# A change to a kernel

A Trainium2 kernel in Tile. Each change is traced through the code before it is run; then its result is given, and at the end why.

## The inputs

From the reference program:

~~~python
D_MODEL = 1024
BATCH = 1
SEQ = 2048
DEPTH = 2
N_MIXERS = 4
CONV_WIDTH = 3
CONV_DIM = D_MODEL
DIL_WINDOWS = (128, 512, 2048)
DIL_RATES = (1, 4, 16)
DIL_HEADS = 8
DIL_HEAD_DIM = D_MODEL // DIL_HEADS
DIL_DIM = DIL_HEADS * DIL_HEAD_DIM
SWA_HALF = 128
SWA_Q_HEADS = 16
SWA_KV_HEADS = 4
SWA_HEAD_DIM = 64
SWA_DIM = SWA_Q_HEADS * SWA_HEAD_DIM
DIFF_HEADS = 8
DIFF_HEAD_DIM = D_MODEL // (2 * DIFF_HEADS)
DIFF_DIM = DIFF_HEADS * 2 * DIFF_HEAD_DIM
Q_BLOCK = 128
ROPE_THETA = 10000.0
NORM_EPS = 1e-6
SUBLN_EPS = 1e-5
NEG_INF = -1e30
kernel_name = "hybrid_interleaved_bidir_encoder"
_drawn_inputs = setup_inputs
def setup_inputs(seed: int = 0) -> dict:
    key = jax.random.key(seed)
    ks = iter(jax.random.split(key, 32))
    nrm = lambda shape, s: jax.random.normal(next(ks), shape, jnp.float32) * s
    D = D_MODEL
    nA, nB, nC, nD = (_layers_of_type(t) for t in range(N_MIXERS))
    G = len(DIL_RATES)
    swa_in = 2 * SWA_DIM + 2 * SWA_KV_HEADS * SWA_HEAD_DIM
    return dict(
        x=nrm((BATCH, SEQ, D), 1.0),
        c=nrm((BATCH, D), 1.0),
        norm_g=1.0 + nrm((DEPTH, D), 0.02),
        w_mod=nrm((DEPTH, D, 3 * D), 0.5 * D ** -0.5),
        b_mod=nrm((DEPTH, 3 * D), 0.02),
        conv_w_in=nrm((nA, D, 4 * CONV_DIM), D ** -0.5),
        conv_k=nrm((nA, CONV_WIDTH, CONV_DIM), CONV_WIDTH ** -0.5),
        conv_w_out=nrm((nA, CONV_DIM, D), CONV_DIM ** -0.5),
        dil_w_in=nrm((nB, D, (2 * G + 2) * DIL_DIM), D ** -0.5),
        dil_w_out=nrm((nB, DIL_DIM, D), DIL_DIM ** -0.5),
        swa_w_in=nrm((nC, D, swa_in), D ** -0.5),
        swa_sink=nrm((nC, SWA_Q_HEADS), 1.0),
        swa_w_out=nrm((nC, SWA_DIM, D), SWA_DIM ** -0.5),
        diff_w_in=nrm((nD, D, 4 * DIFF_DIM), D ** -0.5),
        diff_lambda=nrm((nD, 4, DIFF_HEAD_DIM), 0.1),
        diff_subln_g=1.0 + nrm((nD, 2 * DIFF_HEAD_DIM), 0.02),
        diff_w_out=nrm((nD, DIFF_DIM, D), DIFF_DIM ** -0.5),
        final_g=1.0 + nrm((D,), 0.02),
    )
def setup_inputs(seed=0):
    import zlib
    import numpy as np
    out = dict(_drawn_inputs(seed))
    spreads = {}
    factors = {'norm_g': 5.216, 'final_g': 2.87}
    for name, (base, spread) in spreads.items():
        noise = np.random.default_rng([zlib.crc32(name.encode()), seed]).standard_normal(out[name].shape)
        drawn = base * np.exp(spread * noise) if base else spread * noise
        out[name] = __import__('jax').numpy.asarray(drawn.astype(out[name].dtype))
    for name, factor in factors.items():
        out[name] = (out[name] * factor).astype(out[name].dtype)
    return out
~~~

## The kernel

This version passes the check below. Parts that the changes do not touch are left out, as marked.

~~~python
import concourse.bass as bass
import concourse.tile as tile
from concourse import mybir
from concourse.masks import make_identity
F32 = mybir.dt.float32
F32R = mybir.dt.float32r
AF = mybir.ActivationFunctionType
ALU = mybir.AluOpType
AX = mybir.AxisListType
PSUM = bass.MemoryType.PSUM
DRAM = bass.MemoryType.DRAM
P = 128
S = 2048
D = 1024
KT = D // P
CH = 512
NCH = S // CH
NH = 8
NG = 3
RATES = (1, 4, 16)
EPS = 1e-6
SCALE = 128.0 ** -0.5
C_C, C_G, C_FG, C_B, C_K, C_END = 0, 8, 24, 32, 80, 104
def build(tc, nc, a):
    V, SC, G, PE, SY = nc.vector, nc.scalar, nc.gpsimd, nc.tensor, nc.sync
    const = tc.alloc_tile_pool(name="const", bufs=1)
    dram = tc.alloc_tile_pool(name="dram", bufs=1, space=DRAM)
    x1_d = [dram.tile([P, KT, CH], F32, name=f"x1_d{c}") for c in range(NCH)]
    q_d = [[dram.tile([P, S], F32, name=f"q_d{h}_{g}") for g in range(NG)] for h in range(NH)]
    k_d = [[dram.tile([P, S], F32, name=f"k_d{h}_{g}") for g in range(NG)] for h in range(NH)]
    z_d = [dram.tile([P, S], F32, name=f"z_d{h}") for h in range(NH)]
    v_d = [dram.tile([S, P], F32, name=f"v_d{h}") for h in range(NH)]
    y_d = [dram.tile([P, S], F32, name=f"y_d{h}") for h in range(NH)]
    st_d = [dram.tile([2, NG, S], F32, name=f"st_d{h}") for h in range(NH)]
    al_d = [dram.tile([NG, S], F32, name=f"al_d{h}") for h in range(NH)]
    sm = const.tile([P, C_END], F32, name="sm")
    SY.dma_start(out=sm, in_=a["small"])
    ident = const.tile([P, P], F32, name="ident")
    make_identity(nc, ident)
    ones = const.tile([P, P], F32, name="ones")
    V.memset(ones, 1.0)
    sc = const.tile([P, KT], F32, name="sc")
    SC.activation(out=sc, in_=sm[:, C_C:C_C + KT], func=AF.Silu)
    mod = const.tile([P, 48], F32, name="mod")
    amul = const.tile([P, 2 * KT], F32, name="amul")
    tl = const.tile([P, KT], F32, name="tl")
    ps_mm = tc.alloc_tile_pool(name="ps_mm", bufs=7, space=PSUM)
    ps_s = tc.alloc_tile_pool(name="ps_s", bufs=1, space=PSUM)
    def mod_cols(pool, layer, j0, bufs, kb):
        n = 4 * P
        acc = pool.tile([P, n], F32, name="macc", bufs=1)
        for k0 in range(0, KT, kb):
            w = pool.tile([P, kb, n], F32, name="mw", bufs=bufs)
            SY.dma_start(out=w, in_=a["w_mod"][layer, k0 * P:(k0 + kb) * P, j0 * P:j0 * P + n]
                         .rearrange("(k p) n -> p k n", p=P))
            for i in range(kb):
                kt = k0 + i
                if kt == 0:
                    V.tensor_scalar(out=acc, in0=w[:, i, :], scalar1=sc[:, 0:1], scalar2=None, op0=ALU.mult)
                else:
                    V.scalar_tensor_tensor(out=acc, in0=w[:, i, :], scalar=sc[:, kt:kt + 1], in1=acc,
                                           op0=ALU.mult, op1=ALU.add)
        col = layer * 24 + j0
        ps = ps_mm.tile([P, CH], F32, name="mm")
        for j in range(4):
            PE.transpose(out=ps[:, j * P:(j + 1) * P], in_=acc[:, j * P:(j + 1) * P], identity=ident)
        V.tensor_reduce(out=mod[:, col:col + 4], in_=ps.rearrange("p (j k) -> p j k", k=P),
                        op=ALU.add, axis=AX.X)
        V.tensor_tensor(out=mod[:, col:col + 4], in0=mod[:, col:col + 4],
                        in1=sm[:, C_B + col:C_B + col + 4], op=ALU.add)
        if 8 <= j0 < 16:
            o = layer * KT + j0 - 8
            V.scalar_tensor_tensor(out=amul[:, o:o + 4], in0=mod[:, col:col + 4], scalar=1.0,
                                   in1=sm[:, C_G + o:C_G + o + 4], op0=ALU.add, op1=ALU.mult)
    def load_w(w, raws, src, j0=0, ncol=None):
        ncol = ncol or src.shape[-1]
        n = 1024 // src.shape[-1]
        for k0 in range(0, KT, n):
            raw = raws.tile([P, n, src.shape[-1]], F32, name="wraw", bufs=2)
            sl = slice(k0, k0 + n)
            cl = slice(j0, j0 + src.shape[-1])
            SY.dma_start(out=raw, in_=src[:, sl, :])
            SC.copy(out=w[:, 0, sl, cl], in_=raw)
            G.tensor_tensor(out=w[:, 1, sl, cl], in0=raw, in1=w[:, 0, sl, cl].bitcast(F32), op=ALU.subtract)
    def load_pair(wpool, s0, s1=None):
        w = wpool.tile([P, 2, KT, 2 * P], F32R, name="w", bufs=2)
        load_w(w, wpool, s0)
        if s1 is not None:
            load_w(w, wpool, s1, P)
        return w
    def gemm(ps, lhs, rhs, kts=range(KT), start=True, stop=True):
        n = len(kts)
        for i, kt in enumerate(kts):
            for j, (l, r) in enumerate(((0, 0), (0, 1), (1, 0))):
                PE.matmul(ps, lhs(l, kt), rhs(r, kt), start=start and i == 0 and j == 0,
                          stop=stop and i == n - 1 and j == 2)
    def w_of(w, j=0):
        return lambda l, kt: w[:, l, kt, j * P:(j + 1) * P]
    def h_of(slot, lo=0, n=None):
        hi = lo + (n or slot.shape[-1])
        return lambda r, kt: slot[:, r, kt, lo:hi]
    def split(hi, lo, src):
        SC.copy(out=hi, in_=src)
        V.tensor_tensor(out=lo, in0=src, in1=hi.bitcast(F32), op=ALU.subtract)
    def rstd_pe(pool, xs, n):
        ps = ps_s.tile([P, CH], F32, name="ss")
        for kt, x in enumerate(xs):
            sq = pool.tile([P, CH], F32, name="sq", bufs=2)[:, 0:n]
            SC.activation(out=sq, in_=x, func=AF.Square)
            PE.matmul(ps[:, 0:n], ones, sq, start=kt == 0, stop=kt == KT - 1)
        return rstd_ps(pool, ps, n)
    def rstd_of(pool, acc, n):
        ps = ps_s.tile([P, CH], F32, name="ss")
        PE.matmul(ps[:, 0:n], ones, acc[:, 0:n], start=True, stop=True)
        return rstd_ps(pool, ps, n)
    def rstd_ps(pool, ps, n):
        var = pool.tile([P, CH], F32, name="var", bufs=1)[:, 0:n]
        r = pool.tile([P, CH], F32, name="rstd", bufs=1)[:, 0:n]
        V.tensor_scalar(out=var, in0=ps[:, 0:n], scalar1=1.0 / D, scalar2=EPS, op0=ALU.mult, op1=ALU.add)
        SC.activation(out=r, in_=var, func=AF.Sqrt)
        V.reciprocal(out=r, in_=r)
        V.scalar_tensor_tensor(out=var, in0=var, scalar=-0.5, in1=r, op0=ALU.mult, op1=ALU.mult)
        V.tensor_tensor(out=var, in0=var, in1=r, op=ALU.mult)
        V.scalar_tensor_tensor(out=r, in0=var, scalar=1.5, in1=r, op0=ALU.add, op1=ALU.mult)
        return r
    class SumSq:
        def __init__(self, pool, n):
            self.pool, self.n = pool, n
            self.acc = pool.tile([P, CH], F32, name="acc", bufs=2)[:, 0:n]
            self.first = True
        def add(self, x):
            if self.first:
                SC.activation(out=self.acc, in_=x, func=AF.Square)
                self.first = False
                return
            sq = self.pool.tile([P, CH], F32, name="sq", bufs=1)[:, 0:self.n]
            SC.activation(out=sq, in_=x, func=AF.Square)
            V.tensor_tensor(out=self.acc, in0=self.acc, in1=sq, op=ALU.add)
    def modulate(slot, xs, r, layer):
        for kt in range(KT):
            x = xs[kt]
            o = layer * KT + kt
            am = amul[:, o:o + 1]
            sh = mod[:, layer * 24 + kt:layer * 24 + kt + 1]
            hi, lo = slot[:, 0, kt, :], slot[:, 1, kt, :]
            if kt % 2 == 0:
                V.scalar_tensor_tensor(out=x, in0=x, scalar=am, in1=r, op0=ALU.mult, op1=ALU.mult)
                SC.activation(out=hi, in_=x, func=AF.Identity, bias=sh)
                V.scalar_tensor_tensor(out=lo, in0=x, scalar=sh, in1=hi.bitcast(F32), op0=ALU.add, op1=ALU.subtract)
            else:
                G.tensor_tensor(out=x, in0=x, in1=r, op=ALU.mult)
                V.tensor_scalar(out=x, in0=x, scalar1=am, scalar2=sh, op0=ALU.mult, op1=ALU.add)
                SC.copy(out=hi, in_=x)
                G.tensor_tensor(out=lo, in0=x, in1=hi.bitcast(F32), op=ALU.subtract)
    def load_xs(pool, src, o, n, w=None):
        xs = []
        for kt in range(KT):
            x = pool.tile([P, w or CH], F32, name="xk" if w is None else "xh", bufs=10 if w is None else KT)[:, 0:n]
            SY.dma_start(out=x, in_=src[:, kt, o:o + n])
            xs.append(x)
        return xs
    def norm(pool, slot, xs, layer):
        n = slot.shape[-1]
        s = SumSq(pool, n)
        for x in xs:
            s.add(x)
        modulate(slot, xs, rstd_of(pool, s.acc, n), layer)
    wp = tc.alloc_tile_pool(name="wp", bufs=2, side="right")
    hp = tc.alloc_tile_pool(name="hA", bufs=1, side="right")
    st = tc.alloc_tile_pool(name="st", bufs=1)
    NA = 342
    hA = []
    xs0 = load_xs(st, a["x"], 0, NA)
    r0 = rstd_pe(st, xs0, NA)
    wA = [load_pair(wp, a["w0"][0], a["w0"][1])]
    for j0 in (0, 8, 4, 12):
        mod_cols(st, 0, j0, 3, 2)
    for i in range(3):
        s = hp.tile([P, 2, KT, NA], F32R, name=f"hA{i}")
        if i == 0:
            modulate(s, xs0, r0, 0)
        else:
            xs0 = load_xs(st, a["x"], i * NA, NA)
            modulate(s, xs0, rstd_pe(st, xs0, NA), 0)
        hA.append(s)
    st.release()
    yp = tc.alloc_tile_pool(name="yp", bufs=2)
    bgs = iter([(0, 16), (0, 20), (1, 0), (1, 4), (1, 8), (1, 12), (1, 16), (1, 20)])
    def in_proj(half, hs, ys):
        lp = tc.alloc_tile_pool(name=f"l0{half}", bufs=2)
        T0 = 0 if half == 0 else S // 2
        n_in = [s.shape[-1] for s in hs]
        tot = sum(n_in)
        for e in range(KT):
            t = lp.tile([P, 1028], F32, name="t")
            if half == 0:
                V.memset(t[:, 0:1], 0.0)
                w = wA.pop() if wA else load_pair(wp, a["w0"][4 * e], a["w0"][4 * e + 1])
            else:
                V.tensor_copy(out=t[:, 0:1], in_=tl[:, e:e + 1])
                V.memset(t[:, tot + 1:tot + 2], 0.0)
                w = load_pair(wp, a["w0"][4 * e], a["w0"][4 * e + 1])
            o = 0
            for s, n in zip(hs, n_in):
                pc = ps_mm.tile([P, CH], F32, name="mm")[:, 0:n]
                gemm(pc, w_of(w, 0), h_of(s))
                px = ps_mm.tile([P, CH], F32, name="mm")[:, 0:n]
                gemm(px, w_of(w, 1), h_of(s))
                cg = lp.tile([P, CH], F32, name="cg")[:, 0:n]
                SC.copy(out=cg, in_=pc)
                V.tensor_tensor(out=t[:, 1 + o:1 + o + n], in0=px, in1=cg, op=ALU.mult)
                o += n
            if half == 0:
                V.tensor_copy(out=tl[:, e:e + 1], in_=t[:, S // 2:S // 2 + 1])
            w = load_pair(wp, a["w0"][4 * e + 2], a["w0"][4 * e + 3])
            o = 0
            for s, n in zip(hs, n_in):
                n = min(n, S // 2 - o)
                pz = ps_mm.tile([P, CH], F32, name="mm")[:, 0:n]
                gemm(pz, w_of(w, 0), h_of(s, 0, n))
                pb = ps_mm.tile([P, CH], F32, name="mm")[:, 0:n]
                gemm(pb, w_of(w, 1), h_of(s, 0, n))
                u = lp.tile([P, CH], F32, name="u")[:, 0:n]
                SC.activation(out=u, in_=pz, func=AF.Silu)
                V.tensor_tensor(out=u, in0=pb, in1=u, op=ALU.mult)
                cv = lp.tile([P, CH], F32, name="cv")[:, 0:n]
                kc = [sm[:, C_K + q * KT + e:C_K + q * KT + e + 1] for q in range(3)]
                SC.activation(out=cv, in_=t[:, o:o + n], func=AF.Copy, scale=kc[0])
                V.scalar_tensor_tensor(out=cv, in0=t[:, o + 1:o + 1 + n], scalar=kc[1], in1=cv,
                                       op0=ALU.mult, op1=ALU.add)
                V.scalar_tensor_tensor(out=cv, in0=t[:, o + 2:o + 2 + n], scalar=kc[2], in1=cv,
                                       op0=ALU.mult, op1=ALU.add)
                V.tensor_tensor(out=cv, in0=cv, in1=u, op=ALU.mult)
                for c in range(2):
                    lo, hi = max(o, c * CH), min(o + n, (c + 1) * CH)
                    if lo < hi:
                        sl = slice(lo - c * CH, hi - c * CH)
                        split(ys[c][:, 0, e, sl], ys[c][:, 1, e, sl], cv[:, lo - o:hi - o])
                o += n
            if e % 2:
                mod_cols(lp, *next(bgs), 2, 1)
        lp.release()
    def y_tile():
        return yp.tile([P, 2, KT, CH], F32R, name="y")
    ys = [y_tile(), y_tile()]
    in_proj(0, hA, ys)
    hp.release()
    hp = tc.alloc_tile_pool(name="hB", bufs=2, side="right")
    op = tc.alloc_tile_pool(name="oA", bufs=1)
    hB = []
    for pd in range(KT // 2):
        w = load_pair(wp, a["wo0"][2 * pd], a["wo0"][2 * pd + 1])
        for c in range(2):
            for j in range(2):
                d = 2 * pd + j
                x = op.tile([P, CH], F32, name="xo", bufs=2)
                SY.dma_start(out=x, in_=a["x"][:, d, c * CH:(c + 1) * CH])
                ps = ps_mm.tile([P, CH], F32, name="mm")
                gemm(ps, w_of(w, j), h_of(ys[c]))
                V.scalar_tensor_tensor(out=x, in0=ps, scalar=mod[:, 16 + d:17 + d], in1=x,
                                       op0=ALU.mult, op1=ALU.add)
                SY.dma_start(out=x1_d[c][:, d, :], in_=x)
        if pd < 2:
            s = hp.tile([P, 2, KT, CH], F32R, name="hB")
            norm(op, s, load_xs(op, a["x"], (pd + 2) * CH, CH), 0)
            hB.append(s)
    op.release()
    ys = [y_tile(), y_tile()]
    in_proj(1, hB, ys)
    hp.release()
    hp = tc.alloc_tile_pool(name="hC", bufs=2, side="right")
    op = tc.alloc_tile_pool(name="oB", bufs=1)
    h1 = {}
    for c in (2, 3):
        xs = load_xs(op, a["x"], c * CH, CH)
        ss = SumSq(op, CH)
        for pd in range(KT // 2):
            w = load_pair(wp, a["wo0"][2 * pd], a["wo0"][2 * pd + 1])
            for j in range(2):
                d = 2 * pd + j
                ps = ps_mm.tile([P, CH], F32, name="mm")
                gemm(ps, w_of(w, j), h_of(ys[c - 2]))
                V.scalar_tensor_tensor(out=xs[d], in0=ps, scalar=mod[:, 16 + d:17 + d], in1=xs[d],
                                       op0=ALU.mult, op1=ALU.add)
                SY.dma_start(out=x1_d[c][:, d, :], in_=xs[d])
                ss.add(xs[d])
            if c == 2 and pd in (0, 2):
                cc = pd // 2
                h1[cc] = hp.tile([P, 2, KT, CH], F32R, name="hC")
                for lo in (0, CH // 2):
                    norm(op, h1[cc][:, :, :, lo:lo + CH // 2], load_xs(op, x1_d[cc], lo, CH // 2, CH // 2), 1)
        r = rstd_of(op, ss.acc, CH)
        h1[c] = y_tile()
        modulate(h1[c], xs, r, 1)
    def z_part(w, pr, cs):
        for c in cs:
            for j in range(2):
                ps = ps_mm.tile([P, CH], F32, name="mm")
                gemm(ps, w_of(w, j), h_of(h1[c]))
                zs = op.tile([P, CH], F32, name="xk", bufs=10)
                SC.activation(out=zs, in_=ps, func=AF.Silu)
                SY.dma_start(out=z_d[2 * pr + j][:, c * CH:(c + 1) * CH], in_=zs)
    wz = [load_pair(wp, a["wz"][0], a["wz"][1]), load_pair(wp, a["wz"][2], a["wz"][3])]
    z_part(wz[0], 0, (0, 1, 2))
    z_part(wz[1], 1, (0, 1, 2))
    z_part(wz[0], 0, (3,))
    z_part(wz[1], 1, (3,))
    for pr in (2, 3):
        z_part(load_pair(wp, a["wz"][2 * pr], a["wz"][2 * pr + 1]), pr, range(NCH))
    op.release()
    l1 = tc.alloc_tile_pool(name="l1", bufs=1)
    cos = l1.tile([P, S], F32, name="cos")
    sin = l1.tile([P, S], F32, name="sin")
    SY.dma_start(out=cos, in_=a["cos"])
    SY.dma_start(out=sin, in_=a["sin"])
    l1v = tc.alloc_tile_pool(name="l1v", bufs=1)
    for p in range(NCH):
        w = load_pair(wp, a["wv"][p])
        for c in range(NCH):
            vt = l1v.tile([P, 4, 2 * P], F32, name="vt", bufs=2)
            for tb in range(0, 4, 2):
                ps = ps_mm.tile([P, CH], F32, name="mm")
# ... lines 323 to 330 left out
    l1r = tc.alloc_tile_pool(name="l1r", bufs=2)
    for hd in range(NH):
        for g in range(NG):
# ... lines 334 to 337 left out
            Rs = [l1r.tile([P, S], F32, name=f"R{j}", bufs=1) for j in range(2)]
            for c in (3, 2, 0, 1):
                cs = slice(c * CH, (c + 1) * CH)
                for j in range(2):
                    ps = ps_mm.tile([P, CH], F32, name="mm")
                    gemm(ps, w_of(w, j), h_of(h1[c]))
                    sw = l1r.tile([P, CH], F32, name="sw", bufs=1)
                    SC.copy(out=sw[0:64], in_=ps[64:128])
                    SC.copy(out=sw[64:128], in_=ps[0:64])
                    m1 = l1r.tile([P, CH], F32, name="m1", bufs=1)
                    V.tensor_tensor(out=m1, in0=ps, in1=cos[:, cs], op=ALU.mult)
                    G.tensor_tensor(out=sw, in0=sw, in1=sin[:, cs], op=ALU.mult)
                    V.tensor_tensor(out=Rs[j].rearrange("p (r j) -> p j r", r=r)[:, c * n:(c + 1) * n, :],
                                    in0=m1.rearrange("p (j r) -> p j r", r=r),
                                    in1=sw.rearrange("p (j r) -> p j r", r=r), op=ALU.add)
            SY.dma_start(out=q_d[hd][g], in_=Rs[0])
            SY.dma_start(out=k_d[hd][g], in_=Rs[1])
    l1r.release()
    l1.release()
    yp.release()
    hp.release()
    wp.release()
    ps_s.release()
    ps_mm.release()
    LAG = 38
    UN = 24
    sl2 = tc.alloc_tile_pool(name="sl2", bufs=1)
    qkp = tc.alloc_tile_pool(name="qkp", bufs=2)
    at = tc.alloc_tile_pool(name="at", bufs=2, side="right")
    ps_t = tc.alloc_tile_pool(name="ps_t", bufs=3, space=PSUM)
    ps_o = tc.alloc_tile_pool(name="ps_o", bufs=2, space=PSUM)
    ps_q = tc.alloc_tile_pool(name="ps_q", bufs=3, space=PSUM, side="right")
    mask = at.tile([P, 7 * P], F32, name="mask", bufs=1)
    SY.dma_start(out=mask, in_=a["mask"])
    NB = (16, 4, 1)
    stats, qk, prs, als, vts, zts, Os, po_now, aqs, pts = {}, {}, {}, {}, {}, {}, {}, {}, {}, {}
    def block(g, b):
        res, i = divmod(b, NB[g])
        base = res * (S // RATES[g])
        if g == 2:
            return base, [(base, b)], 6 * P
        last = S // RATES[g] - P
        vi = i if g == 0 else 4 * i + res
        step = 1 if g == 0 else 4
        chunks = [(base + max(0, i * P - 64), vi), (base + min(last, i * P + 64), vi + step)]
        return base + i * P, chunks, (2 if i == 0 else 4 if i == NB[g] - 1 else 0) * P
    def load_qk(hd, g, u):
        if u == 0:
            qk[hd, g] = [qkp.tile([P, S], F32, name=n) for n in ("q", "k")]
            SY.dma_start(out=qk[hd, g][0], in_=q_d[hd][g])
            SY.dma_start(out=qk[hd, g][1], in_=k_d[hd][g])
    def pass1(hd, g, u):
        if u == 0 and g == 0:
            stats[hd] = at.tile([P, NG, 2, 16], F32, name="stat")
        q, k = qk[hd, g]
        stat = stats[hd]
        pq = ps_q.tile([P, 2, 2 * P], F32, name="pq")
        pr = at.tile([P, 2, 2 * P], F32, name="pr", bufs=LAG + 2)
        prs[hd, g, u] = pr
        for j in range(2):
            b = 2 * u + j
            q0, chunks, mcol = block(g, b)
            n = len(chunks) * P
            if n == P or chunks[1][0] - chunks[0][0] == P:
                PE.matmul(pq[:, j, 0:n], q[:, q0:q0 + P], k[:, chunks[0][0]:chunks[0][0] + n], start=True, stop=True)
            else:
                for ci, (kk, _) in enumerate(chunks):
                    PE.matmul(pq[:, j, ci * P:(ci + 1) * P], q[:, q0:q0 + P], k[:, kk:kk + P], start=True, stop=True)
            V.tensor_tensor_reduce(out=pr[:, j, 0:n], in0=pq[:, j, 0:n], in1=mask[:, mcol:mcol + n],
                                   scale=-SCALE, scalar=3.0e38, op0=ALU.add, op1=ALU.min,
                                   accum_out=stat[:, g, 0, b:b + 1])
            SC.activation(out=pr[:, j, 0:n], in_=pr[:, j, 0:n], func=AF.Exp, scale=-1.0,
                          bias=stat[:, g, 0, b:b + 1], accum_out=stat[:, g, 1, b:b + 1])
    def exchange_a(hd):
        stat = stats.pop(hd)
        pst = ps_t.tile([P, 2, 2, P], F32, name="pt").rearrange("p a b q -> p (a b q)")
        PE.transpose(out=pst[0:96, 0:P], in_=stat.rearrange("p g s b -> p (g s b)"), identity=ident)
        sT = at.tile([96, P], F32, name="sT", bufs=1)
        SC.copy(out=sT[0:32].rearrange("p (r a) -> p r a", r=16),
                in_=pst[0:32, 0:P].rearrange("p (a r) -> p r a", r=16))
        SC.copy(out=sT[32:64].rearrange("p (b a) -> p b a", b=4),
                in_=pst[32:64, 0:P].rearrange("p (a b) -> p b a", b=4))
        SC.copy(out=sT[64:96], in_=pst[64:96, 0:P])
        for s_ in range(2):
            SY.dma_start(out=st_d[hd][s_, 0].rearrange("(r i a) -> i r a", r=16, a=8),
                         in_=sT[16 * s_:16 * s_ + 16].rearrange("p (r a) -> p r a", r=16))
            for res in range(4):
                p0 = 32 + 16 * s_ + 4 * res
                SY.dma_start(out=st_d[hd][s_, 1].rearrange("(b r i a) -> r i b a", b=4, r=4, a=32)[res],
                             in_=sT[p0:p0 + 4].rearrange("p (b a) -> p b a", b=4))
            SY.dma_start(out=st_d[hd][s_, 2].rearrange("(r a) -> r a", a=P), in_=sT[64 + 16 * s_:64 + 16 * s_ + 16])
    def exchange_b(hd):
        al = at.tile([P, 2, NG, 16], F32, name="al", bufs=1)
        SY.dma_start(out=al, in_=st_d[hd].rearrange("s g (q t) -> q s g t", t=16))
        nm = at.tile([P, 16], F32, name="nm", bufs=1)
        V.tensor_tensor(out=nm, in0=al[:, 0, 0, :], in1=al[:, 0, 1, :], op=ALU.min)
        V.tensor_tensor(out=nm, in0=nm, in1=al[:, 0, 2, :], op=ALU.min)
        ex = at.tile([P, NG, 16], F32, name="ex", bufs=1)
        for g in range(NG):
            V.tensor_tensor(out=ex[:, g, :], in0=nm, in1=al[:, 0, g, :], op=ALU.subtract)
        SC.activation(out=ex, in_=ex, func=AF.Exp)
        V.tensor_tensor(out=al[:, 1], in0=al[:, 1], in1=ex, op=ALU.mult)
        V.tensor_tensor(out=nm, in0=al[:, 1, 0, :], in1=al[:, 1, 1, :], op=ALU.add)
        V.tensor_tensor(out=nm, in0=nm, in1=al[:, 1, 2, :], op=ALU.add)
        V.reciprocal(out=nm, in_=nm)
        for g in range(NG):
            V.tensor_tensor(out=ex[:, g, :], in0=ex[:, g, :], in1=nm, op=ALU.mult)
        SY.dma_start(out=al_d[hd].rearrange("g (q t) -> q g t", t=16), in_=ex)
    def exchange_c(hd):
        aT = at.tile([16, NG, P], F32, name="aT", bufs=1)
        SY.dma_start(out=aT[:, 0, :].rearrange("p (r a) -> p r a", r=16),
                     in_=al_d[hd][0].rearrange("(r i a) -> i r a", r=16, a=8))
# ... lines 450 to 452 left out
        SY.dma_start(out=aT[:, 2, :], in_=al_d[hd][2].rearrange("(r a) -> r a", a=P))
        aQ = at.tile([16, 2, P], F32, name="aQ", bufs=1)
        V.tensor_copy(out=aQ[:, 0, :].rearrange("p (a r) -> p r a", r=16),
                      in_=aT[:, 0, :].rearrange("p (r a) -> p r a", r=16))
        V.tensor_copy(out=aQ[:, 1, :].rearrange("p (a b) -> p b a", b=4),
                      in_=aT[:, 1, :].rearrange("p (b a) -> p b a", b=4))
        aqs[hd] = (aQ, aT)
    def exchange_d(hd):
        aQ, aT = aqs.pop(hd)
        pa = ps_t.tile([P, 2, 2, P], F32, name="pt").rearrange("p a b q -> p (a b q)")
        for g in range(NG):
            PE.transpose(out=pa[:, 16 * g:16 * g + 16], in_=aQ[:, g, :] if g < 2 else aT[:, 2, :],
                         identity=ident[0:16, 0:16])
        als[hd] = at.tile([P, NG * 16], F32, name="alq")
        V.tensor_copy(out=als[hd], in_=pa[:, 0:48])
    def load_v(hd, g, u):
        if u:
            return
        vt = at.tile([P, 20, P], F32, name="v")
# ... lines 472 to 483 left out
        vts[hd, g] = vt
    def scale(hd, g, u):
        pr, al = prs[hd, g, u], als[hd]
        n = P if g == 2 else 2 * P
        for j in range(2):
            b = 2 * u + j
            eng = G if j == 0 and u % 2 == 0 else V
            eng.tensor_scalar(out=pr[:, j, 0:n], in0=pr[:, j, 0:n], scalar1=al[:, 16 * g + b:16 * g + b + 1],
                              scalar2=None, op0=ALU.mult)
    def flip(hd, g, u):
        pr = prs.pop((hd, g, u))
        pt = ps_t.tile([P, 2, 2, P], F32, name="pt")
# ... lines 496 to 499 left out
        ptS = at.tile([P, 2, 2, P], F32, name="ptS", bufs=3)
# ... lines 501 to 505 left out
    def apply(hd, g, u):
        if u == 0 and g == 0:
            Os[hd] = at.tile([P, S], F32, name="O")
        if u == 0 and g == 2:
            zts[hd] = at.tile([P, S], F32, name="zt", bufs=1)
            SY.dma_start(out=zts[hd], in_=z_d[hd])
        vt, ptS = vts[hd, g], pts.pop((hd, g, u))
        if u % 2 == 0:
            po_now[0] = ps_o.tile([P, 4, P], F32, name="po")
# ... lines 515 to 523 left out
        O = Os[hd]
        src = po.rearrange("p b q -> p (b q)")
        if g == 0:
            SC.copy(out=O[:, b4 * P:(b4 + 4) * P], in_=src)
        else:
            n = 4 // NB[g]
            dst = O.rearrange("p (j r) -> p r j", r=RATES[g])[:, b4 // NB[g]:b4 // NB[g] + n, :]
            V.tensor_tensor(out=dst, in0=src.rearrange("p (r j) -> p r j", r=n), in1=dst, op=ALU.add)
    def finish(hd):
        O, zt = Os.pop(hd), zts.pop(hd)
        for c in range(NCH) if hd == NH - 1 else ():
            cs = slice(c * CH, (c + 1) * CH)
            V.tensor_tensor(out=O[:, cs], in0=O[:, cs], in1=zt[:, cs], op=ALU.mult)
            if c == 0:
                split(y0[:, 0, hd, :], y0[:, 1, hd, :], O[:, cs])
        if hd < NH - 1:
            V.tensor_tensor(out=O[:, 0:CH], in0=O[:, 0:CH], in1=zt[:, 0:CH], op=ALU.mult)
            split(y0[:, 0, hd, :], y0[:, 1, hd, :], O[:, 0:CH])
            G.tensor_tensor(out=O[:, CH:], in0=O[:, CH:], in1=zt[:, CH:], op=ALU.mult)
        G.dma_start(out=y_d[hd], in_=O)
    order = [(hd, g, u) for hd in range(NH) for g in range(NG) for u in range(8)]
    def stream(t):
        for what, lag in ((load_qk, -4), (pass1, 0), (load_v, LAG - 8), (scale, LAG - 3), (flip, LAG), (apply, LAG + 1)):
            if 0 <= t - lag < len(order):
                what(*order[t - lag])
        for what, lag in ((exchange_a, 0), (exchange_b, 4), (exchange_c, 8), (exchange_d, 11), (finish, LAG + 3)):
            k = t - (UN - 1) - lag
            if k >= 0 and k % UN == 0 and k // UN < NH:
                what(k // UN)
    y0 = sl2.tile([P, 2, KT, CH], F32R, name="y0")
    for t in range(-4, len(order)):
        stream(t)
    qkp.release()
    ps_q.release()
    wp = tc.alloc_tile_pool(name="wp2", bufs=3)
    ps_m = tc.alloc_tile_pool(name="ps_m", bufs=3, space=PSUM, side="right")
    def wo1(pool, d, bufs):
        w = pool.tile([P, 2, KT, P], F32R, name="wo", bufs=bufs)
        load_w(w, wp, a["wo1"][d])
        return w
    def load_y(slot, pool, c, kts=range(KT)):
        for kt in kts:
            yt = pool.tile([P, CH], F32, name="yt", bufs=1)
            SY.dma_start(out=yt, in_=y_d[kt][:, c * CH:(c + 1) * CH])
            split(slot[:, 0, kt, :], slot[:, 1, kt, :], yt)
    wos = [wo1(wp, d, 3) for d in range(3)]
    early = []
    for t in range(len(order), len(order) + LAG + 4):
        stream(t)
        d, m = divmod(t - len(order), 4)
        if m == 3 and d < 3:
            ps = ps_m.tile([P, CH], F32, name="mo")
            gemm(ps, w_of(wos[d]), h_of(y0), range(KT - 2), stop=False)
            early.append(ps)
    for kt in (KT - 2, KT - 1):
        for d in range(3):
            gemm(early[d], w_of(wos[d]), h_of(y0), [kt], start=False, stop=kt == KT - 1)
    at.release()
    ps_o.release()
    ps_t.release()
    ps_m2 = tc.alloc_tile_pool(name="ps_m2", bufs=4, space=PSUM)
    ps_s = tc.alloc_tile_pool(name="ps_s2", bufs=1, space=PSUM)
    wp3 = tc.alloc_tile_pool(name="wp3", bufs=5, side="right")
    o1 = tc.alloc_tile_pool(name="o1", bufs=2, side="right")
    for d in range(3, KT):
        wos.append(wo1(wp3, d, 5))
    def out_chunk(c, lo, n, y, pre=()):
        xs = load_xs(o1, x1_d[c], lo, n)
        ss = SumSq(o1, n)
        for d in range(KT):
            if d < len(pre):
                ps = pre[d]
            else:
                ps = ps_m2.tile([P, CH], F32, name="mo2")[:, 0:n]
                gemm(ps, w_of(wos[d]), h_of(y, lo, n))
            V.scalar_tensor_tensor(out=xs[d], in0=ps, scalar=mod[:, 40 + d:41 + d], in1=xs[d],
                                   op0=ALU.mult, op1=ALU.add)
            ss.add(xs[d])
        r = rstd_of(o1, ss.acc, n)
        for d in range(KT):
            V.scalar_tensor_tensor(out=xs[d], in0=xs[d], scalar=sm[:, C_FG + d:C_FG + d + 1],
                                   in1=r, op0=ALU.mult, op1=ALU.mult)
            SY.dma_start(out=a["out"][:, d, c * CH + lo:c * CH + lo + n], in_=xs[d])
    out_chunk(0, 0, CH, y0, early)
    for c in range(1, NCH):
        y = o1.tile([P, 2, KT, CH], F32R, name="y1", bufs=2)
        load_y(y, o1, c)
        for lo, n in ([(0, CH)] if c < NCH - 1 else [(0, CH // 2), (CH // 2, CH // 2)]):
            out_chunk(c, lo, n, y)
    for p_ in (o1, wp3, ps_s, ps_m2, ps_m, wp, sl2, dram, const):
        p_.release()
def kernel(x, c, norm_g, w_mod, b_mod, conv_w_in, conv_k, conv_w_out, dil_w_in, dil_w_out,
           swa_w_in, swa_sink, swa_w_out, diff_w_in, diff_lambda, diff_subln_g, diff_w_out, final_g):
    import numpy as np
    import concourse.bacc as bacc
    from concourse.bass_utils import run_bass_kernel_spmd
    con = np.ascontiguousarray
    x, c, norm_g, w_mod, b_mod = (np.asarray(t) for t in (x, c, norm_g, w_mod, b_mod))
    conv_w_in, conv_k, conv_w_out = (np.asarray(t) for t in (conv_w_in, conv_k, conv_w_out))
    dil_w_in, dil_w_out, final_g = (np.asarray(t) for t in (dil_w_in, dil_w_out, final_g))
    def tiles(w, n=P):
        return con(w.reshape(KT, P, -1, n).transpose(2, 1, 0, 3))
    arrays = {}
    arrays["x"] = con(x[0].reshape(S, KT, P).transpose(2, 1, 0))
    cols = np.concatenate([c.reshape(-1, P), norm_g.reshape(-1, P), final_g.reshape(-1, P),
                           b_mod.reshape(-1, P), conv_k.reshape(-1, P)], axis=0)
    arrays["small"] = con(cols.T)
    arrays["w_mod"] = con(w_mod)
    wi = tiles(conv_w_in[0]).reshape(4, KT, P, KT, P)
    arrays["w0"] = con(wi[[1, 2, 3, 0]].transpose(1, 0, 2, 3, 4)).reshape(4 * KT, P, KT, P)
    arrays["wo0"] = tiles(conv_w_out[0])
    wd = tiles(dil_w_in[0])
    wq = wd[0:24].reshape(NG, NH, P, KT, P)
    wk = wd[24:48].reshape(NG, NH, P, KT, P)
    arrays["wqk"] = con(np.stack([wq, wk], axis=2).transpose(1, 0, 2, 3, 4, 5)).reshape(48, P, KT, P)
    arrays["wv"] = tiles(con(dil_w_in[0][:, 6144:7168]), 2 * P)
    arrays["wz"] = con(wd[56:64])
    arrays["wo1"] = tiles(dil_w_out[0])
    inv = (10000.0 ** (-np.arange(0, P, 2, dtype=np.float64) / P)).astype(np.float32)
    ang = np.arange(S, dtype=np.float32)[:, None] * inv[None, :]
    cs, sn = np.cos(ang).T, np.sin(ang).T
    arrays["cos"] = con(np.concatenate([cs, cs], axis=0))
    arrays["sin"] = con(np.concatenate([-sn, sn], axis=0))
    qi = np.arange(P)[:, None]
    ki = np.arange(P)[None, :]
    band = lambda off: np.where(np.abs(ki + off - qi) <= 64, 0.0, -1e30).astype(np.float32)
    left, right, mid = band(-64), band(64), band(0)
    first = np.where(ki < 64, mid, np.float32(-1e30))
    last = np.where(ki >= 64, mid, np.float32(-1e30))
    arrays["mask"] = con(np.concatenate([left, right, first, right, left, last, mid], axis=1))
    nc = bacc.Bacc("TRN2", target_bir_lowering=False, num_devices=1)
    aps = {}
    for n, v in arrays.items():
        aps[n] = nc.dram_tensor(f"in_{n}", v.shape, F32, kind="ExternalInput").ap()
    aps["out"] = nc.dram_tensor("out", (P, KT, S), F32, kind="ExternalOutput").ap()
    with tile.TileContext(nc) as tc:
        build(tc, nc, aps)
    r = run_bass_kernel_spmd(nc, [{f"in_{n}": v for n, v in arrays.items()}], core_ids=[0])
    out = np.asarray(r.results[0]["out"]).reshape(P, KT, S)
    return con(out.transpose(2, 1, 0)).reshape(1, S, D)
~~~

## The check

Each version is built for the chip and then run in the instruction-level simulator with its race detector on. The run must end, and the outputs must be finite and agree with the reference within bounds. A version can fail by a data race, a semaphore race, a deadlock, NaN or inf, wrong values, a read of memory that it has not written, or a refusal by the build. The simulator fills memory that was never written with NaN and refuses most reads of bytes that still belong to an earlier tile. Tile gives a tile its slot at its first write; tiles of one tag take their slots in the order in which the code first writes them, while other ready work may be reordered; a deadlock over slots is found when the kernel is built.

## Change 1, to the kernel above

~~~diff
--- before.py
+++ after.py
@@ -46,34 +46,43 @@
     tl = const.tile([P, KT], F32, name="tl")
     ps_mm = tc.alloc_tile_pool(name="ps_mm", bufs=7, space=PSUM)
     ps_s = tc.alloc_tile_pool(name="ps_s", bufs=1, space=PSUM)
-    def mod_cols(pool, layer, j0, bufs, kb):
+    def mod_cols(pool, layer, j0, bufs, kb, on_pe=False):
         n = 4 * P
+        ps = ps_mm.tile([P, CH], F32, name="mm")
         acc = pool.tile([P, n], F32, name="macc", bufs=1)
+        row = ps_mm.tile([P, CH], F32, name="mm") if on_pe else None
         for k0 in range(0, KT, kb):
             w = pool.tile([P, kb, n], F32, name="mw", bufs=bufs)
             SY.dma_start(out=w, in_=a["w_mod"][layer, k0 * P:(k0 + kb) * P, j0 * P:j0 * P + n]
                          .rearrange("(k p) n -> p k n", p=P))
             for i in range(kb):
                 kt = k0 + i
-                if kt == 0:
+                if on_pe:
+                    PE.matmul(row[0:1, :], sc[:, kt:kt + 1], w[:, i, :], start=kt == 0, stop=kt == KT - 1)
+                elif kt == 0:
                     V.tensor_scalar(out=acc, in0=w[:, i, :], scalar1=sc[:, 0:1], scalar2=None, op0=ALU.mult)
                 else:
                     V.scalar_tensor_tensor(out=acc, in0=w[:, i, :], scalar=sc[:, kt:kt + 1], in1=acc,
                                            op0=ALU.mult, op1=ALU.add)
         col = layer * 24 + j0
-        ps = ps_mm.tile([P, CH], F32, name="mm")
-        for j in range(4):
-            PE.transpose(out=ps[:, j * P:(j + 1) * P], in_=acc[:, j * P:(j + 1) * P], identity=ident)
-        V.tensor_reduce(out=mod[:, col:col + 4], in_=ps.rearrange("p (j k) -> p j k", k=P),
-                        op=ALU.add, axis=AX.X)
-        V.tensor_tensor(out=mod[:, col:col + 4], in0=mod[:, col:col + 4],
-                        in1=sm[:, C_B + col:C_B + col + 4], op=ALU.add)
+        if on_pe:
+            SC.copy(out=acc[0:1, :], in_=row[0:1, :])
+            for j in range(4):
+                PE.transpose(out=ps[:, j:j + 1], in_=acc[0:1, j * P:(j + 1) * P], identity=ident[0:1, 0:1])
+            V.tensor_tensor(out=mod[:, col:col + 4], in0=ps[:, 0:4],
+                            in1=sm[:, C_B + col:C_B + col + 4], op=ALU.add)
+        else:
+            for j in range(4):
+                PE.transpose(out=ps[:, j * P:(j + 1) * P], in_=acc[:, j * P:(j + 1) * P], identity=ident)
+            V.tensor_reduce(out=mod[:, col:col + 4], in_=ps.rearrange("p (j k) -> p j k", k=P),
+                            op=ALU.add, axis=AX.X)
+            V.tensor_tensor(out=mod[:, col:col + 4], in0=mod[:, col:col + 4],
+                            in1=sm[:, C_B + col:C_B + col + 4], op=ALU.add)
         if 8 <= j0 < 16:
             o = layer * KT + j0 - 8
             V.scalar_tensor_tensor(out=amul[:, o:o + 4], in0=mod[:, col:col + 4], scalar=1.0,
                                    in1=sm[:, C_G + o:C_G + o + 4], op0=ALU.add, op1=ALU.mult)
-    def load_w(w, raws, src, j0=0, ncol=None):
-        ncol = ncol or src.shape[-1]
+    def load_w(w, raws, src, j0=0, eng=None):
         n = 1024 // src.shape[-1]
         for k0 in range(0, KT, n):
             raw = raws.tile([P, n, src.shape[-1]], F32, name="wraw", bufs=2)
@@ -81,12 +90,12 @@
             cl = slice(j0, j0 + src.shape[-1])
             SY.dma_start(out=raw, in_=src[:, sl, :])
             SC.copy(out=w[:, 0, sl, cl], in_=raw)
-            G.tensor_tensor(out=w[:, 1, sl, cl], in0=raw, in1=w[:, 0, sl, cl].bitcast(F32), op=ALU.subtract)
-    def load_pair(wpool, s0, s1=None):
+            (eng or G).tensor_tensor(out=w[:, 1, sl, cl], in0=raw, in1=w[:, 0, sl, cl].bitcast(F32), op=ALU.subtract)
+    def load_pair(wpool, s0, s1=None, eng=None):
         w = wpool.tile([P, 2, KT, 2 * P], F32R, name="w", bufs=2)
         load_w(w, wpool, s0)
         if s1 is not None:
-            load_w(w, wpool, s1, P)
+            load_w(w, wpool, s1, P, eng)
         return w
     def gemm(ps, lhs, rhs, kts=range(KT), start=True, stop=True):
         n = len(kts)
@@ -109,13 +118,13 @@
             SC.activation(out=sq, in_=x, func=AF.Square)
             PE.matmul(ps[:, 0:n], ones, sq, start=kt == 0, stop=kt == KT - 1)
         return rstd_ps(pool, ps, n)
-    def rstd_of(pool, acc, n):
+    def rstd_of(pool, acc, n, rpool=None, rname="rstd"):
         ps = ps_s.tile([P, CH], F32, name="ss")
         PE.matmul(ps[:, 0:n], ones, acc[:, 0:n], start=True, stop=True)
-        return rstd_ps(pool, ps, n)
-    def rstd_ps(pool, ps, n):
+        return rstd_ps(pool, ps, n, rpool, rname)
+    def rstd_ps(pool, ps, n, rpool=None, rname="rstd"):
         var = pool.tile([P, CH], F32, name="var", bufs=1)[:, 0:n]
-        r = pool.tile([P, CH], F32, name="rstd", bufs=1)[:, 0:n]
+        r = (rpool or pool).tile([P, CH], F32, name=rname, bufs=1)[:, 0:n]
         V.tensor_scalar(out=var, in0=ps[:, 0:n], scalar1=1.0 / D, scalar2=EPS, op0=ALU.mult, op1=ALU.add)
         SC.activation(out=r, in_=var, func=AF.Sqrt)
         V.reciprocal(out=r, in_=r)
@@ -138,7 +147,7 @@
             V.tensor_tensor(out=self.acc, in0=self.acc, in1=sq, op=ALU.add)
     def modulate(slot, xs, r, layer):
         for kt in range(KT):
-            x = xs[kt]
+            x = xs(kt) if callable(xs) else xs[kt]
             o = layer * KT + kt
             am = amul[:, o:o + 1]
             sh = mod[:, layer * 24 + kt:layer * 24 + kt + 1]
@@ -152,13 +161,12 @@
                 V.tensor_scalar(out=x, in0=x, scalar1=am, scalar2=sh, op0=ALU.mult, op1=ALU.add)
                 SC.copy(out=hi, in_=x)
                 G.tensor_tensor(out=lo, in0=x, in1=hi.bitcast(F32), op=ALU.subtract)
-    def load_xs(pool, src, o, n, w=None):
-        xs = []
-        for kt in range(KT):
-            x = pool.tile([P, w or CH], F32, name="xk" if w is None else "xh", bufs=10 if w is None else KT)[:, 0:n]
-            SY.dma_start(out=x, in_=src[:, kt, o:o + n])
-            xs.append(x)
-        return xs
+    def load_x1(pool, src, bufs):
+        x = pool.tile([P, CH], F32, name="xk", bufs=bufs)[:, 0:src.shape[-1]]
+        SY.dma_start(out=x, in_=src)
+        return x
+    def load_xs(pool, src, o, n, bufs):
+        return [load_x1(pool, src[:, kt, o:o + n], bufs) for kt in range(KT)]
     def norm(pool, slot, xs, layer):
         n = slot.shape[-1]
         s = SumSq(pool, n)
@@ -170,17 +178,19 @@
     st = tc.alloc_tile_pool(name="st", bufs=1)
     NA = 342
     hA = []
-    xs0 = load_xs(st, a["x"], 0, NA)
+    xs0 = load_xs(st, a["x"], 0, NA, 16)
     r0 = rstd_pe(st, xs0, NA)
+    mod_cols(st, 0, 0, 3, 2)
+    mod_cols(st, 0, 8, 3, 2, True)
     wA = [load_pair(wp, a["w0"][0], a["w0"][1])]
-    for j0 in (0, 8, 4, 12):
-        mod_cols(st, 0, j0, 3, 2)
+    mod_cols(st, 0, 4, 3, 2)
+    mod_cols(st, 0, 12, 3, 2, True)
     for i in range(3):
         s = hp.tile([P, 2, KT, NA], F32R, name=f"hA{i}")
         if i == 0:
             modulate(s, xs0, r0, 0)
         else:
-            xs0 = load_xs(st, a["x"], i * NA, NA)
+            xs0 = load_xs(st, a["x"], i * NA, NA, 16)
             modulate(s, xs0, rstd_pe(st, xs0, NA), 0)
         hA.append(s)
     st.release()
@@ -242,14 +252,18 @@
         lp.release()
     def y_tile():
         return yp.tile([P, 2, KT, CH], F32R, name="y")
+    rp = tc.alloc_tile_pool(name="rp", bufs=1)
     ys = [y_tile(), y_tile()]
     in_proj(0, hA, ys)
     hp.release()
+    def wo0(pd):
+        return load_pair(wp, a["wo0"][2 * pd], a["wo0"][2 * pd + 1], V)
     hp = tc.alloc_tile_pool(name="hB", bufs=2, side="right")
     op = tc.alloc_tile_pool(name="oA", bufs=1)
     hB = []
+    ss = [SumSq(op, CH) for c in range(2)]
     for pd in range(KT // 2):
-        w = load_pair(wp, a["wo0"][2 * pd], a["wo0"][2 * pd + 1])
+        w = wo0(pd)
         for c in range(2):
             for j in range(2):
                 d = 2 * pd + j
@@ -260,10 +274,12 @@
                 V.scalar_tensor_tensor(out=x, in0=ps, scalar=mod[:, 16 + d:17 + d], in1=x,
                                        op0=ALU.mult, op1=ALU.add)
                 SY.dma_start(out=x1_d[c][:, d, :], in_=x)
+                ss[c].add(x)
         if pd < 2:
             s = hp.tile([P, 2, KT, CH], F32R, name="hB")
-            norm(op, s, load_xs(op, a["x"], (pd + 2) * CH, CH), 0)
+            norm(op, s, load_xs(op, a["x"], (pd + 2) * CH, CH, 9), 0)
             hB.append(s)
+    r01 = [rstd_of(op, ss[c].acc, CH, rp, f"r{c}") for c in range(2)]
     op.release()
     ys = [y_tile(), y_tile()]
     in_proj(1, hB, ys)
@@ -271,11 +287,17 @@
     hp = tc.alloc_tile_pool(name="hC", bufs=2, side="right")
     op = tc.alloc_tile_pool(name="oB", bufs=1)
     h1 = {}
+    XB = 12
+    w = None
     for c in (2, 3):
-        xs = load_xs(op, a["x"], c * CH, CH)
+        xs = load_xs(op, a["x"], c * CH, CH, XB)
         ss = SumSq(op, CH)
-        for pd in range(KT // 2):
-            w = load_pair(wp, a["wo0"][2 * pd], a["wo0"][2 * pd + 1])
+        pds = range(KT // 2) if c == 2 else range(KT // 2 - 1, -1, -1)
+        keep = {} if c == 2 else keep
+        for i, pd in enumerate(pds):
+            w = keep.pop(pd) if pd in keep else wo0(pd)
+            if c == 2 and pd >= KT // 2 - 2:
+                keep[pd] = w
             for j in range(2):
                 d = 2 * pd + j
                 ps = ps_mm.tile([P, CH], F32, name="mm")
@@ -284,11 +306,10 @@
                                        op0=ALU.mult, op1=ALU.add)
                 SY.dma_start(out=x1_d[c][:, d, :], in_=xs[d])
                 ss.add(xs[d])
-            if c == 2 and pd in (0, 2):
-                cc = pd // 2
+            if c == 2 and i in (0, 2):
+                cc = i // 2
                 h1[cc] = hp.tile([P, 2, KT, CH], F32R, name="hC")
-                for lo in (0, CH // 2):
-                    norm(op, h1[cc][:, :, :, lo:lo + CH // 2], load_xs(op, x1_d[cc], lo, CH // 2, CH // 2), 1)
+                modulate(h1[cc], lambda kt: load_x1(op, x1_d[cc][:, kt, :], XB), r01[cc], 1)
         r = rstd_of(op, ss.acc, CH)
         h1[c] = y_tile()
         modulate(h1[c], xs, r, 1)
@@ -297,7 +318,7 @@
             for j in range(2):
                 ps = ps_mm.tile([P, CH], F32, name="mm")
                 gemm(ps, w_of(w, j), h_of(h1[c]))
-                zs = op.tile([P, CH], F32, name="xk", bufs=10)
+                zs = op.tile([P, CH], F32, name="xk", bufs=XB)
                 SC.activation(out=zs, in_=ps, func=AF.Silu)
                 SY.dma_start(out=z_d[2 * pr + j][:, c * CH:(c + 1) * CH], in_=zs)
     wz = [load_pair(wp, a["wz"][0], a["wz"][1]), load_pair(wp, a["wz"][2], a["wz"][3])]
@@ -308,6 +329,7 @@
     for pr in (2, 3):
         z_part(load_pair(wp, a["wz"][2 * pr], a["wz"][2 * pr + 1]), pr, range(NCH))
     op.release()
+    rp.release()
     l1 = tc.alloc_tile_pool(name="l1", bufs=1)
     cos = l1.tile([P, S], F32, name="cos")
     sin = l1.tile([P, S], F32, name="sin")
@@ -359,15 +381,16 @@
     wp.release()
     ps_s.release()
     ps_mm.release()
-    LAG = 38
+    LAG = 37
     UN = 24
-    sl2 = tc.alloc_tile_pool(name="sl2", bufs=1)
+    mk = tc.alloc_tile_pool(name="mk", bufs=1)
+    sl2 = tc.alloc_tile_pool(name="sl2", bufs=1, side="right")
     qkp = tc.alloc_tile_pool(name="qkp", bufs=2)
     at = tc.alloc_tile_pool(name="at", bufs=2, side="right")
     ps_t = tc.alloc_tile_pool(name="ps_t", bufs=3, space=PSUM)
     ps_o = tc.alloc_tile_pool(name="ps_o", bufs=2, space=PSUM)
     ps_q = tc.alloc_tile_pool(name="ps_q", bufs=3, space=PSUM, side="right")
-    mask = at.tile([P, 7 * P], F32, name="mask", bufs=1)
+    mask = mk.tile([P, 7 * P], F32, name="mask")
     SY.dma_start(out=mask, in_=a["mask"])
     NB = (16, 4, 1)
     stats, qk, prs, als, vts, zts, Os, po_now, aqs, pts = {}, {}, {}, {}, {}, {}, {}, {}, {}, {}
@@ -392,7 +415,7 @@
         q, k = qk[hd, g]
         stat = stats[hd]
         pq = ps_q.tile([P, 2, 2 * P], F32, name="pq")
-        pr = at.tile([P, 2, 2 * P], F32, name="pr", bufs=LAG + 2)
+        pr = at.tile([P, 2, 2 * P], F32, name="pr", bufs=LAG + 1)
         prs[hd, g, u] = pr
         for j in range(2):
             b = 2 * u + j
@@ -543,30 +566,35 @@
         G.dma_start(out=y_d[hd], in_=O)
     order = [(hd, g, u) for hd in range(NH) for g in range(NG) for u in range(8)]
     def stream(t):
-        for what, lag in ((load_qk, -4), (pass1, 0), (load_v, LAG - 8), (scale, LAG - 3), (flip, LAG), (apply, LAG + 1)):
+        units = ((load_qk, -4), (pass1, 0), (load_v, LAG - 8), (scale, LAG - 3), (flip, LAG), (apply, LAG + 1))
+        heads = ((exchange_a, 0), (exchange_b, 4), (exchange_c, 8), (exchange_d, 11), (finish, LAG + 3))
+        for what, lag in units[:2]:
             if 0 <= t - lag < len(order):
                 what(*order[t - lag])
-        for what, lag in ((exchange_a, 0), (exchange_b, 4), (exchange_c, 8), (exchange_d, 11), (finish, LAG + 3)):
+        for what, lag in heads:
             k = t - (UN - 1) - lag
             if k >= 0 and k % UN == 0 and k // UN < NH:
                 what(k // UN)
+        for what, lag in units[2:]:
+            if 0 <= t - lag < len(order):
+                what(*order[t - lag])
     y0 = sl2.tile([P, 2, KT, CH], F32R, name="y0")
     for t in range(-4, len(order)):
         stream(t)
     qkp.release()
     ps_q.release()
-    wp = tc.alloc_tile_pool(name="wp2", bufs=3)
+    wp = tc.alloc_tile_pool(name="wp2", bufs=4)
     ps_m = tc.alloc_tile_pool(name="ps_m", bufs=3, space=PSUM, side="right")
     def wo1(pool, d, bufs):
         w = pool.tile([P, 2, KT, P], F32R, name="wo", bufs=bufs)
-        load_w(w, wp, a["wo1"][d])
+        load_w(w, wp, a["wo1"][d], 0, V if d % 2 or d > 3 else G)
         return w
     def load_y(slot, pool, c, kts=range(KT)):
         for kt in kts:
-            yt = pool.tile([P, CH], F32, name="yt", bufs=1)
+            yt = pool.tile([P, CH], F32, name="xk", bufs=12)
             SY.dma_start(out=yt, in_=y_d[kt][:, c * CH:(c + 1) * CH])
             split(slot[:, 0, kt, :], slot[:, 1, kt, :], yt)
-    wos = [wo1(wp, d, 3) for d in range(3)]
+    wos = [wo1(wp, d, 4) for d in range(4)]
     early = []
     for t in range(len(order), len(order) + LAG + 4):
         stream(t)
@@ -583,12 +611,12 @@
     ps_t.release()
     ps_m2 = tc.alloc_tile_pool(name="ps_m2", bufs=4, space=PSUM)
     ps_s = tc.alloc_tile_pool(name="ps_s2", bufs=1, space=PSUM)
-    wp3 = tc.alloc_tile_pool(name="wp3", bufs=5, side="right")
+    wp3 = tc.alloc_tile_pool(name="wp3", bufs=4, side="right")
     o1 = tc.alloc_tile_pool(name="o1", bufs=2, side="right")
-    for d in range(3, KT):
-        wos.append(wo1(wp3, d, 5))
+    for d in range(4, KT):
+        wos.append(wo1(wp3, d, 4))
     def out_chunk(c, lo, n, y, pre=()):
-        xs = load_xs(o1, x1_d[c], lo, n)
+        xs = load_xs(o1, x1_d[c], lo, n, 12)
         ss = SumSq(o1, n)
         for d in range(KT):
             if d < len(pre):
@@ -610,7 +638,7 @@
         load_y(y, o1, c)
         for lo, n in ([(0, CH)] if c < NCH - 1 else [(0, CH // 2), (CH // 2, CH // 2)]):
             out_chunk(c, lo, n, y)
-    for p_ in (o1, wp3, ps_s, ps_m2, ps_m, wp, sl2, dram, const):
+    for p_ in (o1, wp3, ps_s, ps_m2, ps_m, wp, sl2, mk, dram, const):
         p_.release()
 def kernel(x, c, norm_g, w_mod, b_mod, conv_w_in, conv_k, conv_w_out, dil_w_in, dil_w_out,
            swa_w_in, swa_sink, swa_w_out, diff_w_in, diff_lambda, diff_subln_g, diff_w_out, final_g):
~~~

### Trace

1. Hunks, in the diff's order.
- `mod_cols`: `ps` is made earlier; with `on_pe` a `row` tile (tag `mm`, 7 banks) takes matmuls and `acc[0:1]` is transposed as columns.
- `load_w`/`load_pair`: the engine for the low half is a parameter.
- `rstd_of`/`rstd_ps`: the result tile may live in another pool under another name.
- `modulate` accepts a callable. `load_xs` takes `bufs`; `load_x1` is new; tag `xk` everywhere.
- Prologue: `xk` 16 deep; the first two `mod_cols` calls now ahead of `load_pair`, two of the four on PE.
- New pool `rp` on the left above `yp`; `wo0(pd)` uses V.
- `oA` phase: two `SumSq(op, CH)` kept through the loop, `r01` formed after it, `xk` 9 deep.
- `oB` phase: `XB = 12`, weights kept in `keep`, `h1[0]` and `h1[1]` made by `modulate` with `r01`.
- Attention: `LAG` 37, pool `mk` for the mask, `sl2` on the right, `pr` with `LAG + 1` slots, heads issued before the later units.
- Tail: `wp2` holds four `wo`, `wp3` four, `yt` becomes `xk`; the release list gains `mk`.

2. `mod_cols` on PE. `PE.matmul(row[0:1, :], sc[:, kt:kt + 1], w[:, i, :], ...)` contracts 128 partitions with M=1, N=512 fp32, which is one bank. Start is set at kt=0 and stop at kt=7. `SC.copy(out=acc[0:1, :], in_=row[0:1, :])` writes exactly the bytes the four transposes read. Each transpose takes [1,128] with a 1×1 identity into `ps[:, j:j+1]`, and V reads only `ps[:, 0:4]`. Could a later transpose's flag wipe an earlier column? The Trainium skill's PSUM page says that only bits are cleared, not data, and nothing accumulates here. The vector add has one PSUM input, which is legal. Closed.

3. Order in the prologue. `modulate(s, xs0, r0, 0)` needs `mod` columns 0–7 and `amul` 0–7. The calls j0 = 0, 8, 4, 12 all precede it, and `amul` comes from j0 = 8 and 12. The `xk` ring of 16 holds two sets of 8. Closed by the call order.

4. Pools as stacks. Left: const, yp, rp, then lp or op; `op.release()` then `rp.release()` precede `l1`. Later left: mk, qkp, and after `qkp.release()` wp2. Right: sl2, at, and after `at.release()` wp3, o1. The final list `(o1, wp3, ps_s, ps_m2, ps_m, wp, sl2, mk, dram, const)` pops each side in order.

5. `oA` phase, the retained sums. The lines are `ss = [SumSq(op, CH) for c in range(2)]` and, in the class, `self.acc = pool.tile([P, CH], F32, name="acc", bufs=2)`. So tag `acc` in `op` has two slots. Is there a third user in the loop? `norm` contains `s = SumSq(pool, n)` and is called with `op` for pd < 2, so the pool sees four `acc` tiles: ss[0], ss[1], norm at pd=0, norm at pd=1.

6. First trip, pd=0. c=0, d=0: `ss[0].add(x)` takes the first branch and writes acc slot A. d=1 writes `sq` (tag `sq`, `bufs=1`) and adds into A. c=1, d=0: `ss[1].add` writes slot B; d=1 adds through `sq`. Then `norm` calls `s.add(xs[0])`, whose `SC.activation(out=self.acc, in_=x, func=AF.Square)` is the first write of the third `acc` tile. Slots A and B are both taken.

7. When does A or B come free? Their last readers are the matmuls of `r01 = [rstd_of(op, ss[c].acc, CH, rp, f"r{c}") for c in range(2)]`, after pd=3. Before those lie the adds of pd=1, 2 and 3. So the third `acc` waits for the adds of later trips.

8. Could reordering run those later trips ahead of `norm`? Each add there (pd ≥ 1, neither being the first) writes a new `sq` tile. Tag `sq` has one slot, and tiles of one tag are first written in code order. Inside `norm`, `s.add(xs[1])` to `s.add(xs[7])` create seven `sq` tiles which precede those of pd=1. The first may be written once the slot is free, but it is released only after `V.tensor_tensor(out=self.acc, in0=self.acc, in1=sq, op=ALU.add)`, which needs norm's `acc`, not yet written. So the pd=1 `sq` waits for norm's `sq`, norm's `sq` waits for norm's `acc`, norm's `acc` waits for A or B, and A and B wait for the pd=1 adds. The cycle does not depend on timing.

9. Did the earlier version have that cycle? There `oA` used `SumSq` only inside `norm`, each sum consumed by `rstd_of(pool, s.acc, n)` before the next, so at most two `acc` tiles lived at once. In the `oB` phase `ss` is one per c and `norm` is no longer called, so two slots suffice there. The cycle is particular to `oA`.

10. `oB` phase. `xs` holds 8 of 12 `xk` slots; `load_x1` inside `modulate` rotates the other 4, and each is consumed in its own trip. The lambda's `cc` is used at once, before rebinding. `keep` holds pd=2 and pd=3 in the two `w` slots; c=3 runs pd 3, 2, 1, 0, so pd=1 loads after the gemm of pd=3 frees a slot. `r01` lives in `rp` until after `op`. Bytes per partition: op 34816, wp 40960, hC 65536, yp 65536, rp 4096, const 1760, in all 212704 against about 208 KiB. It fits.

11. Attention. Unit 38's `pr` is the 39th and needs the slot of unit 0; `flip(0)` is issued at t=37, before `pass1` at t=38. `scale` of unit 0 is at t=34 and `exchange_d(0)` at 23+11=34; heads now precede `units[2:]`, so `als[0]` exists. `finish(0)` at t=63 follows `apply` of unit 23 at t=61. The last `finish` is at t=231, inside the range ending at 232.

12. Space while `at` and `wp2` overlap, from the printed tiles: const 1760, mk 3584, sl2 32768, wp2 40960. `at`: pr 77824, stat 768, sT 512, al 384, nm 64, ex 192, aT 1536, aQ 1024, alq 384, v 20480, ptS 6144, O 16384, zt 8192, together 133888. The total is 212960, 32 bytes under 212992. The SBUF page gives about 208 KiB usable, and flip, load_v and apply are partly left out, so this stays a small risk of refusal rather than a finding.

13. Tail. Four `wo` in wp2 and four in wp3 cover the eight uses of `wos`. o1 is 65536 + 24576 + 4096 + 2048 + 4096 = 100352; with wp3 32768, sl2 32768, wp2 40960, mk 3584 and const 1760 it comes to 212192, which fits. The `xk` ring of 12 serves `load_y` and then `load_xs`, each in code order; the splits free their slots without needing the later loads.

14. Weighing. The `acc`/`sq` cycle in `oA` is met on every schedule and is found while the build places slots. The narrow space total is only a possible fault. The forecast is a deadlock over the two `acc` slots, at the first `norm` after pd=0.

Verdict before the run: it deadlocks (chance of passing: 4 in 100).

### Result

The version was refused by the build.

~~~text
ValueError: Not enough space for pool "wp2" with 40 kb per partition, max_allocated=0 in MemoryType.SB. There was 39.875 kb per partition left
  Pool allocated at kernel.py:586
  line 688, in kernel: build(tc, nc, aps)
  line 642, in build: p_.release()
~~~

## Trying a fix

The message gives `wp2` a need of 40 kb, 40960 bytes, and 39.875 kb, 40832 bytes, left: 128 short. Step 12 called this a small risk; its 172000 bytes for const, mk, sl2 and `at` miss the implied use by 160. The fourth `wo` slot, 8192 bytes, sets it off, the smaller `pr` returning 4096. A repair must release 128 bytes; `stat` offers 384, since `stats.pop(hd)` in `exchange_a` ends its use before the next head's `pass1` starts, and all its users are printed. The refusal also hides the cycle of steps 5 to 8: in `oA`, `norm` needs a third `acc` while two sums are retained. A tag of its own, one slot deep, cures that at 2048 bytes; three `acc` slots everywhere would overfill `oB`.

~~~diff
--- before.py
+++ after.py
@@ -170,8 +170,11 @@
     def norm(pool, slot, xs, layer):
         n = slot.shape[-1]
-        s = SumSq(pool, n)
-        for x in xs:
-            s.add(x)
-        modulate(slot, xs, rstd_of(pool, s.acc, n), layer)
+        acc = pool.tile([P, CH], F32, name="nacc", bufs=1)[:, 0:n]
+        SC.activation(out=acc, in_=xs[0], func=AF.Square)
+        for x in xs[1:]:
+            sq = pool.tile([P, CH], F32, name="sq", bufs=1)[:, 0:n]
+            SC.activation(out=sq, in_=x, func=AF.Square)
+            V.tensor_tensor(out=acc, in0=acc, in1=sq, op=ALU.add)
+        modulate(slot, xs, rstd_of(pool, acc, n), layer)
     wp = tc.alloc_tile_pool(name="wp", bufs=2, side="right")
     hp = tc.alloc_tile_pool(name="hA", bufs=1, side="right")
@@ -412,5 +415,5 @@
     def pass1(hd, g, u):
         if u == 0 and g == 0:
-            stats[hd] = at.tile([P, NG, 2, 16], F32, name="stat")
+            stats[hd] = at.tile([P, NG, 2, 16], F32, name="stat", bufs=1)
         q, k = qk[hd, g]
         stat = stats[hd]
~~~

`wp2` then has 40832 + 384 = 41216 bytes for 40960. In `oA` the two retained sums keep `acc`, and the second `norm` waits only for the first one's matmul, so the cycle is gone. `oA` grows to 34816 bytes and its phase to 212704, the total that the passing kernel's `oB` phase already used. One `stat` slot makes a head's first `pass1` wait for an earlier transpose, without a cycle. An unseen slot fault elsewhere remains possible. Chance of passing: 85 in 100.

The patched version passed the check.

The run confirms that the patched version builds and passes; it was not run on a chip. The patch cures the space shortage; that the `acc` cycle would have stopped the build, and that its hunk was needed, stays unproven. It gives up the overlap of two heads' `stat` tiles. "waits only for the first one's matmul" holds for the `nacc` slot; the second `norm` also waits for `xk` slots. The gap of 160 bytes assumes a limit of exactly 212992; the limit is only known as about 208 KiB and parts of the attention code are left out, so the message does not tell which accounts for the gap.

## Why change 1 failed

Pools that are open together must fit together in a partition, each tag of a pool counted as its slots times its largest tile; that rule shows in the build's message and the printed allocations. Before the change three `wo` slots kept this phase at a printed total of 208864, which protected it although `pr` had two slots more.

On a chip. The build refuses this version, so no program exists and nothing reaches a chip.

The trace in hindsight. Step 12 visited the place and counted the printed tiles correctly to 212960, then called the result "a small risk of refusal rather than a finding". It measured against exactly 212992, although the step itself says "about 208 KiB usable". The sums already showed that the change consumed practically all the space; the exact shortage appears only in the message.

Step 14 called the space total "only a possible fault" and forecast the slot cycle as the failure. The build refused the pool space, so that weighing is false.

The cycle of steps 5 to 8 follows from the printed lines and the slot rules, but no run shows it. The patched version does not have it, since `norm` takes its sum from the tag `nacc`.

To carry over. When a change adds slots or tiles to a pool open beside others, add up every open pool in bytes and treat a margin of a few dozen bytes against an approximate limit as a likely refusal, ranked beside any deadlock found.
